# A change to a kernel

A Trainium2 kernel in raw Bass. Each change is traced through the code before it is run; then its result is given, and at the end why.

## The inputs

From the reference program:

~~~python
D_MODEL = 1024
BATCH = 1
SEQ = 256
DEPTH = 2
D_MIX = D_MODEL
D_CONV = D_MIX // 4
D_POOL = D_MIX // 4
D_ATTN = D_MIX // 2
N_HEADS = 4
HEAD_DIM = D_ATTN // (2 * N_HEADS)
V_DIM = 2 * HEAD_DIM
CONV_WIDTH = 31
POOL_WINDOWS = (2, 4, 8, 16)
N_POOL_GROUPS = len(POOL_WINDOWS)
POOL_GROUP_DIM = D_POOL // N_POOL_GROUPS
D_FF = 256 * ((8 * D_MODEL // 3 + 255) // 256)
D_IN = 2 * D_CONV + D_POOL + 3 * D_ATTN
Q_BLOCK = 128
NORM_EPS = 1e-6
GRID_W = 64
CTX_LEN = 256
N_EVEN = (DEPTH + 1) // 2
N_ODD = DEPTH // 2
EPS = 1e-6
FOURIER_GROUPS = 4
FOURIER_GROUP_DIM = 128
FOURIER_WIDTH = FOURIER_GROUPS * FOURIER_GROUP_DIM
CONV_GROUPS = 4
CONV_WIDTH_2 = 512
CONV_K = 3
EVEN_IN = FOURIER_WIDTH + 3 * CONV_WIDTH_2
EVEN_OUT = FOURIER_WIDTH + CONV_WIDTH_2
N_HEADS_2 = 16
N_KV_HEADS = 4
GQA_GROUP = N_HEADS_2 // N_KV_HEADS
HEAD_DIM_2 = 64
Q_DIM = N_HEADS_2 * HEAD_DIM_2
KV_DIM = N_KV_HEADS * HEAD_DIM_2
QKV_OUT = Q_DIM + 2 * KV_DIM
WINDOW = 128
ATT_BLOCK = 128
def setup_inputs(seed=0):
    out = dict(first_inputs(seed))
    for name, value in second_inputs(seed + 1).items():
        if name != "x":
            out[name + "_2"] = value
    return out
def setup_inputs(seed=0):
    import zlib
    import numpy as np
    out = dict(_drawn_inputs(seed))
    spreads = {}
    factors = {'ffn1_norm': 2.698,
     'conv_dw_bias': 2.738,
     'conv_ln_gain': 4.008,
     'conv_ln_bias': 4.471,
     'q_norm': 3.2,
     'k_norm': 3.308,
     'attn_subln': 3.243,
     'ffn2_norm': 3.976,
     'ctx_2': 2.675,
     'b_mod_2': 2.793,
     'norm_mix_g_2': 4.798,
     'norm_ffn_g_2': 12.941,
     'q_norm_g_2': 45.084,
     'k_norm_g_2': 51.369,
     'sink_logit_2': 8.0,
     'b_router_g_2': 34.945,
     'b_router_e_2': 50.732}
    for name, (base, spread) in spreads.items():
        noise = np.random.default_rng([zlib.crc32(name.encode()), seed]).standard_normal(out[name].shape)
        drawn = base * np.exp(spread * noise) if base else spread * noise
        out[name] = __import__('jax').numpy.asarray(drawn.astype(out[name].dtype))
    for name, factor in factors.items():
        out[name] = (out[name] * factor).astype(out[name].dtype)
    return out
~~~

## The kernel

This version passes the check below. Parts that the changes do not touch are left out, as marked.

~~~python
from contextlib import ExitStack
import concourse.bass as bass
import numpy as np
from concourse import mybir
ALU = mybir.AluOpType
ACT = mybir.ActivationFunctionType
X = mybir.AxisListType.X
F32 = mybir.dt.float32
F32R = mybir.dt.float32r
U32 = mybir.dt.uint32
I32 = mybir.dt.int32
P = 128
D = 1024
KD = D // P
SEQ = 256
DEPTH = 2
RAW = 4
RAW_UP = 6
SPLIT = 3
PC = 256
BANK = 512
# ... lines 22 to 30 stand in the diff
HD = 64
CONV_W = 31
PAD = CONV_W // 2
EXPERTS = 32
GROUPS = 4
PER_GROUP = EXPERTS // GROUPS
NLOG = GROUPS + EXPERTS
# ... lines 38 to 44 left out
def panel_plan():
    base, g = {}, 0
    stages = []
    for l in range(DEPTH):
        stages += [(f"ffn{2 * l}", 3 * FF_UNITS), (f"in{l}", 9), (f"out{l}", 4), (f"ffn{2 * l + 1}", 3 * FF_UNITS)]
    stages += [("even", 8), ("even_out", 4), ("moe0", 6 * EXPERTS), ("extra0", 6 * EXTRA[0]),
               ("odd", 6), ("odd_out", 4), ("moe1", 6 * EXPERTS), ("extra1", 6 * EXTRA[1])]
# ... lines 52 to 89 left out
def build(nc, A, out):
    G0 = panel_plan()
    _, CA = const_table()
    lam_init = [0.8 - 0.6 * float(np.exp(-0.3 * l)) for l in range(DEPTH)]
    slopes = [float(np.exp2(np.float32(-8.0 * (h + 1) / HEADS))) for h in range(HEADS)]
    mod_dram = nc.dram_tensor("mod_rows", (2, 2 * 6 * D), F32, kind="Internal").ap()
    h_dram = nc.dram_tensor("router_rows", (4 * P, D), F32, kind="Internal").ap()
    y_dram = nc.dram_tensor("expert_rows", (BLOCKS[0] * P, D), F32, kind="Internal").ap()
    R0, R1, R2, R3 = 0, 4096, 4096 + 3072, 4096 + 3072 + 3456
    with ExitStack() as ctx:
        def sb(name, shape, dt=F32):
            return ctx.enter_context(nc.sbuf_tensor(name, shape, dt))
        def sem(name):
            return ctx.enter_context(nc.semaphore(name))
        raw = sb("raw", [P, RAW, KD * PC])
        w_hi = sb("w_hi", [P, SPLIT, KD * PC], F32R)
        w_lo = sb("w_lo", [P, SPLIT, KD * PC], F32R)
        t_hi = sb("t_hi", [P, T_COLS], F32R)
        t_lo = sb("t_lo", [P, T_COLS], F32R)
        xres = sb("x_rows", [P, 4, D])
        W = sb("work", [P, R3 + 6144])
# ... lines 111 to 121 stand in the diff
        std = sb("std", [P, 64])
        rs = sb("rstd", [P, 64])
        var = sb("variance", [P, 64])
        rt = sb("rstd_error", [P, 64])
        slot_id = sb("slot_of_token", [P, 4, 2], U32)
        gates = sb("gates", [P, 2, 4])
        table = sb("token_of_slot", [P, BLOCKS[0]], U32)
        table_col = sb("token_of_slot_col", [P, 2], U32)
        extra_id = sb("extra_expert", [P, 8], I32)
        ps = ctx.enter_context(nc.psum_tensor("ps", [P, 8, BANK], F32))
        psf = ps[:, :, :].rearrange("p b c -> p (b c)")
        def k(name):
            a, n = CA[name]
            return K[:, a:a + n]
        def w(a, n):
            return W[:, a:a + n]
        ident, tri, iota = k("ident"), k("tri"), k("iota")
        hrow = w(R0, 4096).rearrange("p (t d) -> p t d", t=4)
        def gain(n):
            return w(R3 + 1024 if n < 7 else R1 + 1024 if n == 7 else R1 + 2048, D)
# ... lines 142 to 146 left out
        up = w(R2, 512).rearrange("p (t n) -> p t n", t=2)
        dT = w(R2 + 512, 512).rearrange("p (c n) -> p c n", c=2)
        sqt = w(R2 + 1024, 1024)
        qn = w(R2 + 2048, 1024)
# ... lines 151 to 162 left out
        osq = w(R2 + 1024, 512)
        on = w(R2 + 1536, 512)
# ... lines 165 to 174 stand in the diff
        a_rows = w(R0, 2048).rearrange("p (t n) -> p t n", t=4)
        pt = w(R0 + 2048, 1024).rearrange("p (b n) -> p b n", b=2)
# ... lines 177 to 181 left out
        prod = w(R2, 1024)
# ... lines 183 to 190 left out
        sq2 = w(R2, 2048)
# ... lines 192 to 198 left out
        yg = [w(a, 2048).rearrange("p (c n) -> p c n", c=2) for a in (R0, R0 + 2048, R1, R2)]
        def r(at, *shape):
            v = w(R2 + at, int(np.prod(shape)))
# ... lines 202 to 204 left out
        r_logit = r(0, 4, NLOG)
# ... lines 206 to 231 left out
        r_inf = r(2072, 2, 4)
# ... lines 233 to 240 stand in the diff
        panel_done = sem("panel_done")
        x_landed = sem("x_landed")
        const_landed = sem("const_landed")
# ... lines 244 to 249 stand in the diff
        gain_landed = sem("gain_landed")
# ... lines 251 to 259 left out
        act_ready = sem("activated_ready")
        x_ready = sem("residual_ready")
# ... lines 262 to 323 left out
        xg_landed = [[sem(f"gathered_{m}_{i}") for i in range(2)] for m in range(DEPTH)]
# ... lines 325 to 343 left out
        gain_src = []
# ... lines 345 to 350 left out
        def expert_layer(p):
            for m, end in ((0, G0["odd"]), (1, 1 << 30)):
                if G0[f"moe{m}"] <= p < end:
                    return m
        def slot(p):
            m = expert_layer(p)
            if m is not None:
                p0 = G0[f"moe{m}"]
                x = (p - p0) % (SPLIT + 1)
                if x == SPLIT:
                    return T(AT + 512, KD * PC)
                p = p0 + x
            return w_hi[:, p % SPLIT, :], w_lo[:, p % SPLIT, :]
        def raw_slot(p):
            m = expert_layer(p)
            if m is None:
                skipped = (6 * EXPERTS + 6 * EXTRA[0]) // RAW if p >= G0["odd"] else 0
                return raw[:, p % RAW, :], landed[p % RAW], 16 * (p // RAW + 1 - skipped)
            y = p - G0[f"moe{m}"]
            x = y % RAW_UP
            at = raw[:, (p - y + x) % RAW, :] if x < RAW else w(R3 + (x - RAW) * KD * PC, KD * PC)
            return at, expert_landed[x], 16 * (BLOCK_BASE[m] + y // RAW_UP + 1)
        def hi3(pair):
            return [v.rearrange("p (k n) -> p k n", k=KD) for v in pair]
        def hi3_down(pair):
# ... lines 376 to 393 stand in the diff
                return wt.rearrange("(k p) n -> p k n", p=P)[:, :, bass.ds(c0, PC)]
# ... lines 395 to 407 stand in the diff
                    load(p0 + 3 * u - 1, p0 + j, cols(wg, u * PC))
                    load(p0 + 3 * u, p0 + j + 1, cols(wu, u * PC))
# ... lines 410 to 419 stand in the diff
                for j, c0 in enumerate(starts):
                    p = G0[name] + j
                    load(p, p, cols(wt, c0))
            for l in range(DEPTH):
                ffn(2 * l, A["ffn1_w_gate"][l], A["ffn1_w_up"][l], A["ffn1_w_down"][l])
                panels(f"in{l}", A["w_in"][l], range(0, 9 * PC, PC))
                panels(f"out{l}", A["w_out"][l], range(0, 4 * PC, PC))
                ffn(2 * l + 1, A["ffn2_w_gate"][l], A["ffn2_w_up"][l], A["ffn2_w_down"][l])
            def moe(m):
                p0 = G0[f"moe{m}"]
                w1, w3, w2 = (A[n][m].rearrange("e a b -> (e a) b") for n in ("w1_2", "w3_2", "w2_2"))
                def up(wt, e, half):
                    return wt.rearrange("(k p) n -> p k n", p=P)[:, bass.ds(e * KD, KD), half * PC:(half + 1) * PC]
                def dn(e, half):
                    return rows(w2, e * 4 + 2 * half)
                def unit(e, half, p, j, e_prev):
                    load(p, j, up(w1, e, half))
                    load(p + 1, j + 1, up(w3, e, half))
                    load(p + 2, j + 2, dn(e_prev, 1 - half), True)
                load(p0, p0, up(w1, 0, 0))
                load(p0 + 1, p0 + 1, up(w3, 0, 0))
                def two_experts(i, j, units=(1, 2, 3, 4)):
                    for v in units:
                        unit(2 * i + v // 2, v % 2, p0 + 12 * i + 3 * v - 1, j + 3 * v - 1, 2 * i + (v - 1) // 2)
                two_experts(0, p0)
                with sp.Fori(1, EXPERTS // 2 - 1) as i:
# ... lines 446 to 449 left out
                sp.wait_ge(table_ready, m + 1)
                used = sp.value_load(extra_used[0:1, 0:1], min_val=0, max_val=EXTRA[m])
                with sp.Fori(0, EXTRA[m] // 2) as i:
                    for v in range(2):
# ... lines 454 to 463 left out
                        with sp.Else():
                            for x in range(6):
                                _, landed_in, count = raw_slot(js[x])
                                sp.wait_ge(landed_in, count - 16 + 32 * i)
                                sp.sem_inc(landed_in, 16)
            panels("even", A["w_in_even_2"][0], range(0, 8 * PC, PC))
            panels("even_out", A["w_out_even_2"][0], range(0, 4 * PC, PC))
            moe(0)
            panels("odd", A["w_qkv_2"][0], range(0, 6 * PC, PC))
            panels("odd_out", A["w_o_2"][0], range(0, 4 * PC, PC))
            moe(1)
        @block.tensor
        def _(pe):
# ... lines 477 to 482 left out
            def norm_T(n):
                nt = NORMS[n]
                pe.wait_ge(row_ready, TILE0[n + 1])
                for j in range(2 * nt):
                    for q in range(4):
                        kk, t = (2 * j + q // 2, q % 2) if nt == 2 else (j, q)
# ... lines 489 to 520 stand in the diff
                                mm = product(ps[:, 4 + 2 * par + c, half * PC:(half + 1) * PC],
                                             at(wt, slice(None), kk, slice(c * P, (c + 1) * P)),
# ... lines 523 to 529 stand in the diff
                        for t in range(2):
                            for half in range(2):
                                mm = product(ps[:, 2 * t + half, :], T(AT + (2 * par + c) * 256 + t * P, P),
                                             at(wt, slice(None), c, slice(half * BANK, (half + 1) * BANK)),
                                             start and c == 0, stop and c == 1)
                    mm.then_inc(panel_done, 1)
                gate_up(0, 0, 0)
                gate_up(1, 2, 1)
                ffn_down(0, p0 + 4, 4, 0, start=True)
# ... lines 539 to 546 stand in the diff
            def mix1(l):
                n = 4 * l + 1
# ... lines 549 to 556 stand in the diff
                                         at(hi3(slot(p + b)), slice(None), kk, slice(c * P, (c + 1) * P)),
                                         T(kk * 256, 256), kk == 0, kk == KD - 1)
# ... lines 559 to 645 left out
                for q in range(4):
                    rows_product(G0[f"out{l}"] + q, lambda kk, t: T(2048 + kk * 256 + t * P, P), 2,
                                 lambda t: ps[:, 2 * t + q // 2, (q % 2) * 256:(q % 2) * 256 + 256])
            for l in range(DEPTH):
# ... lines 650 to 657 left out
            def even():
                p = G0["even"]
                norm_T(8)
                pe.wait_ge(hT_lo, BANK0[9])
# ... lines 662 to 668 stand in the diff
                                         T(kk * 512, 512), kk == 0, kk == KD - 1)
                    mm.then_inc(panel_done, 1)
# ... lines 671 to 680 left out
                def along_seq(i):
                    s, grp = divmod(i, 4)
# ... lines 683 to 702 left out
                for q in range(4):
                    rows_product(G0["even_out"] + q, lambda kk, t: T(kk * 512 + t * P, P),
                                 4, lambda t: ps[:, 2 * t + q // 2, (q % 2) * 256:(q % 2) * 256 + 256])
            def moe(m):
                nt, n = TILES[m], 9 + 2 * m
# ... lines 708 to 713 stand in the diff
                        for kk in range(KD):
                            mm = pe.matmul(ps[:, 0, t * NLOG:(t + 1) * NLOG], lhs(kk, t)[part].bitcast(F32),
                                           router_w[:, m, kk, :], start=kk == 0 and part == 0,
                                           stop=kk == KD - 1 and part == 1)
# ... lines 718 to 729 left out
                def turn(b, par):
                    pe.wait_ge(xg_landed[m][par], 8 * (b - par) + 16)
                    for kk in range(KD):
# ... lines 733 to 739 stand in the diff
                                     at(wt, slice(None), kk, slice(None)), kk == 0, kk == KD - 1)
                    mm.then_inc(panel_done, 1)
                def turn_act(b, half):
                    pe.wait_ge(mact_ready, 2 * (b0 + b) + half + 1)
                    for c in range(2):
# ... lines 745 to 751 stand in the diff
                        pe.wait_ge(y_dve, b0 + b)
                    wt = hi3_down(slot(j))
                    for c in range(2):
                        for h in range(2):
                            mm = product(ps[:, 6 + h, :], T(AT + half * 256 + c * P, P),
                                         at(wt, slice(None), c, slice(h * BANK, (h + 1) * BANK)),
# ... lines 758 to 805 left out
            def odd():
# ... lines 807 to 859 left out
                for q in range(4):
                    rows_product(G0["odd_out"] + q, lambda kk, t: T(kk * 256 + t * P, P), 2,
# ... lines 862 to 864 left out
            odd()
            moe(1)
        @block.scalar
        def _(act):
            def load(dst, src, s):
                act.dma_start(dst, src).then_inc(s, 16)
            def consts(name):
                a, n = CA[name]
                return A["consts"][:, a:a + n]
            def split(p, j=None, i12=0):
                j = p if j is None else j
                m = expert_layer(j)
                src, landed_in, count = raw_slot(j)
                act.wait_ge(landed_in, count + (16 * 12 // (RAW if m is None else RAW_UP)) * i12)
                if m is not None and j >= G0[f"moe{m}"] + SPLIT:
                    act.wait_ge(panel_done, p - SPLIT)
# ... lines 881 to 891 stand in the diff
            act.wait_ge(ones_ready, 1)
            for half in range(2):
# ... lines 894 to 912 stand in the diff
                act.activation(std[:, 63:64], eps[:, 0:1], ACT.Sqrt)
                if n in (0, 8):
                    act.wait_ge(x_landed, 16 if n == 0 else 32)
                if n:
                    act.wait_ge(x_ready, n)
                for t in range(nt // 2, nt):
                    act.activation(hrow[:, t, :], xres[:, t, :], ACT.Square, scale=D ** -0.5, accum_out=ss[:, t:t + 1])
# ... lines 920 to 922 left out
                if n in (3, 7):
                    act.wait_ge(x_ready, 4 if n == 3 else 8)
                if mid is not None:
                    split(mid)
                for j in range(2 * NORMS[n]):
                    act.wait_ge(tr_ready, BANK0[n] + j + 1)
                    act.copy(t_hi[:, j * BANK:(j + 1) * BANK], ps[:, j, :]).then_inc(hT_hi, 1)
                if n < 7:
                    load(gain(n + 1), gain_src[n + 1].partition_broadcast(P), gain_landed)
            def ffn(f):
                p0 = G0[f"ffn{f}"]
                def unit(u, par, i=0, v=0):
                    split(p0 + 3 * u + 2, p0 + 3 * v + 2, i)
                    act.wait_ge(panel_done, p0 + 3 * u + 1 if v else p0 + 2)
                    act.activation(sg1[:, 2 * par:2 * par + 2, :], ps[:, 4 + 2 * par:6 + 2 * par, 0:256], ACT.Tanh,
                                   scale=0.5).then_inc(silu_ready, 1)
                    if v < 10:
                        split(p0 + 3 * u + 3, p0 + 3 * v + 3, i)
                        split(p0 + 3 * u + 4, p0 + 3 * v + 4, i)
                unit(0, 0)
                with act.Fori(0, 2) as i:
                    for v in range(1, 5):
                        unit(4 * i + v, v % 2, i, v)
                unit(9, 1, v=9)
                unit(10, 0, v=10)
                split(p0 + 33)
# ... lines 949 to 954 stand in the diff
                               scale=0.5).then_inc(sig_ready, 1)
                split(p + 4)
                act.wait_ge(panel_done, p + 3)
                act.copy(w(R2, 512), ps[:, 2, :]).then_inc(up_ready, 1)
# ... lines 959 to 961 left out
                act.activation(sqt, psf[:, 3 * BANK:5 * BANK], ACT.Square).then_inc(sq_ready, 1)
# ... lines 963 to 967 left out
                act.activation(sqt, psf[:, 5 * BANK:7 * BANK], ACT.Square).then_inc(sq_ready, 1)
                act.wait_ge(dps_ready, l + 1)
                act.copy(w(R2 + 512, 512), ps[:, 2, :]).then_inc(dT_ready, 1)
# ... lines 971 to 1008 left out
                for i in range(9):
# ... lines 1010 to 1018 left out
                    if i == 8:
                        act.wait_ge(ln_ready, l + 1)
                        for c in range(2):
                            cc = 2 * CONV_W + 2
                            act.activation(ystage[:, c * 256:(c + 1) * 256], conv_acc[:, c, :], ACT.Silu,
# ... lines 1024 to 1030 left out
            def spread_rows(l, v, dst, streams, landed_in):
                for s in streams:
                    a = (6 * l + v) * D
                    load(dst[:, s, :], mod_dram[s, a:a + D].partition_broadcast(P), landed_in)
            def norm_rows(n):
                l, v = divmod(n - 8, 2)
                streams = (0, 1)[:NORMS[n] // 2]
                load(gain(n), gain_src[n].partition_broadcast(P), modb_landed)
                spread_rows(l, 3 * v + 1, sc_rows, streams, modb_landed)
                spread_rows(l, 3 * v, sh_rows, streams, modb_landed)
            for l in range(DEPTH):
                norm(4 * l)
                ffn(2 * l)
                norm(4 * l + 1, mid=G0[f"in{l}"] + 2)
# ... lines 1045 to 1050 stand in the diff
                ffn(2 * l + 1)
                norm(4 * l + 3)
            def even():
                p = G0["even"]
                norm(8, mid=p + 2)
                act.wait_ge(tr_ready, BANK0[9])
                load(w(R0 + 3072, 1024), consts("dft_l"), dftl_landed)
# ... lines 1058 to 1074 left out
                def chan_copy(i):
                    s, grp = divmod(i, 4)
# ... lines 1077 to 1087 left out
            def moe(m):
# ... lines 1089 to 1091 left out
                act.wait_ge(x_ready, 9 + 2 * m)
# ... lines 1093 to 1100 left out
                def rows_hi(b, par):
                    act.wait_ge(xgt_ready, b0 + b + 1)
                    for h in range(2):
                        act.copy(t_hi[:, par * 1024 + h * BANK:par * 1024 + (h + 1) * BANK], ps[:, h, :]).then_inc(xgT_hi, 1)
# ... lines 1105 to 1110 left out
                def out_rows(b, par, done, first=False):
# ... lines 1112 to 1114 left out
                    act.copy(ysb[:, par, 0:BANK], ps[:, 6, :]).then_inc(y_act, 1)
# ... lines 1116 to 1149 left out
                with act.Fori(0, EXTRA[m] // 2) as i:
                    for v in range(2):
# ... lines 1152 to 1165 left out
                        with act.Else():
# ... lines 1167 to 1170 left out
                            act.sem_inc(maT_hi, 2)
                            act.sem_inc(y_act, 1)
# ... lines 1173 to 1179 stand in the diff
                for t in range(nt):
                    act.wait_ge(yg_landed[t], 32 * (m + 1))
                    y1 = yg[t][:, 0, :]
                    act.activation(y1, y1, ACT.Copy, scale=gates[:, 0, t:t + 1]).then_inc(y1_ready, 1)
            def odd():
                p = G0["odd"]
                act.wait_ge(x_ready, 10)
# ... lines 1187 to 1189 left out
                load(w(R3 + 3072, 512), consts("window"), dftl_landed)
# ... lines 1191 to 1194 left out
                act.activation(sq2, psf[:, 0:4 * BANK], ACT.Square).then_inc(sq_ready, 1)
# ... lines 1196 to 1232 left out
                for b in range(4):
                    act.copy(t_hi[:, b * BANK:(b + 1) * BANK], ps[:, 4 + b, :]).then_inc(ao_hi, 1)
# ... lines 1235 to 1245 left out
        def _(dve):
# ... lines 1247 to 1250 left out
            def split(p, j=None):
                j = p if j is None else j
                dve.wait_ge(w_hi_ready, p + 1)
                hi, lo = slot(j)
                rest(lo, raw_slot(j)[0], hi).then_inc(w_ready, 1)
# ... lines 1256 to 1267 left out
            def rstd(a, b, scale, ready, count):
                dve.wait_ge(ready, count)
                dve.tensor_scalar(var[:, a:b], ss[:, a:b], scale, EPS, ALU.mult, ALU.add)
                dve.reciprocal(rs[:, a:b], std[:, a:b])
# ... lines 1272 to 1295 stand in the diff
                    dve.tensor_tensor_reduce(hrow[:, t, :], xres[:, t, :], xres[:, t, :], 1 / D, 0.0,
                                             ALU.mult, ALU.add, ss[:, t:t + 1])
                dve.drain().then_inc(ms_ready, 1)
                if n < 8:
                    dve.wait_ge(gain_landed, 16 * (n + 1))
                if modulated:
                    dve.wait_ge(modb_landed, MODB[n - 8])
                    for s in range(nt // 2):
                        dve.scalar_tensor_tensor(sc_rows[:, s, :], sc_rows[:, s, :], 1.0, gain(n), ALU.add, ALU.mult)
                rstd(0, nt, 1.0, std_ready, n + 1)
                for t in range(nt):
# ... lines 1307 to 1311 left out
                    else:
                        h = dve.scalar_tensor_tensor(dst, xres[:, t, :], rs[:, t:t + 1], gain(n), ALU.mult, ALU.mult)
                        if rows_out:
                            h.then_inc(row_ready, 1)
                if not rows_out:
                    dve.drain().then_inc(x_ready, 1)
            def hT_rest(n, mid=None):
                if mid is not None:
                    split(mid)
                for j in range(2 * NORMS[n]):
                    dve.wait_ge(hT_hi, BANK0[n] + j + 1)
                    a = slice(j * BANK, (j + 1) * BANK)
                    rest(t_lo[:, a], ps[:, j, :], t_hi[:, a]).then_inc(hT_lo, 1)
            def residual(last_panel, scale):
                dve.wait_ge(panel_done, last_panel)
                for t in range(2):
                    dve.scalar_tensor_tensor(xres[:, t, :], psf[:, 2 * t * BANK:(2 * t + 2) * BANK], scale,
                                             xres[:, t, :], ALU.mult, ALU.add)
# ... lines 1330 to 1337 stand in the diff
                    dve.drain()
                    hi, lo = (t.rearrange("p (c n) -> p c n", c=2) for t in T(AT + par * 512, 512))
                    dve.tensor_copy(hi, g)
                    dve.drain()
                    rest(lo, g, hi).then_inc(act_ready, 1)
                    if v < 10:
# ... lines 1344 to 1353 stand in the diff
                residual(p0 + 33, 0.5)
# ... lines 1355 to 1364 left out
                                         ALU.mult, ALU.mult).then_inc(qkn_ready, 1)
# ... lines 1366 to 1371 stand in the diff
                dve.wait_ge(sig_ready, l + 1)
# ... lines 1373 to 1378 left out
                head_norm(psf[:, 3 * BANK:5 * BANK], qn, 16, r1[:, 0:HD], HD ** -0.5, 2 * l + 1, p + 8)
                split(p + 9)
                dve.drain()
                head_norm(psf[:, 5 * BANK:7 * BANK], kn, 16, r1[:, HD:2 * HD], 1.0, 2 * l + 2, p + 10)
# ... lines 1383 to 1474 left out
            def gated_residual(last_panel, nt, gate_rows):
# ... lines 1476 to 1482 left out
                dve.drain().then_inc(x_ready, 1)
# ... lines 1484 to 1538 left out
            def moe(m):
# ... lines 1540 to 1666 left out
                def out_rows(b, par, done, first=False):
# ... lines 1668 to 1670 left out
                    dve.tensor_copy(ysb[:, par, BANK:2 * BANK], ps[:, 7, :]).then_inc(y_dve, 1)
# ... lines 1672 to 1700 left out
                with dve.Fori(0, EXTRA[m] // 2) as i:
                    for v in range(2):
# ... lines 1703 to 1716 left out
                        with dve.Else():
                            dve.drain()
                            dve.sem_inc(w_ready, 6)
# ... lines 1720 to 1736 left out
                dve.drain().then_inc(x_ready, 1)
# ... lines 1738 to 1757 left out
            def odd():
# ... lines 1759 to 1834 left out
        def _(pool):
            def moe(m):
# ... lines 1837 to 1853 left out
                with pool.Fori(0, EXTRA[m] // 2) as i:
# ... lines 1855 to 1860 left out
                for t in range(nt):
                    for kk in range(2):
                        pool.indirect_dma_start(out=yg[t][:, kk, :], out_offset=None, in_=y_dram,
                                                in_offset=bass.IndirectOffsetOnAxis(ap=slot_id[:, t, kk:kk + 1], axis=0)
                                                ).then_inc(yg_landed[t], 16)
            def conv(l):
# ... lines 1867 to 1878 left out
                    pool.drain()
# ... lines 1880 to 1887 stand in the diff
          "ffn2_norm", "ffn2_w_gate", "ffn2_w_up", "ffn2_w_down", "post_norm", "ctx_2", "w_mod_2", "b_mod_2",
          "norm_mix_g_2", "norm_ffn_g_2", "w_in_even_2", "w_out_even_2", "w_qkv_2", "w_o_2", "w1_2", "w3_2", "w2_2"]
def kernel(**inputs):
# ... lines 1891 to 1896 left out
    L = DEPTH
# ... lines 1898 to 1906 left out
    a["cond_cols"] = np.ascontiguousarray(
        np.stack([I["c_2"][0], I["c_ctx_2"]]).reshape(2, KD, P).transpose(2, 1, 0))
    a["router_w"] = np.ascontiguousarray(
        np.concatenate([I["w_router_g_2"], I["w_router_e_2"]], axis=2).reshape(L, KD, P, NLOG).transpose(2, 0, 1, 3))
# ... lines 1911 to 1913 left out
    a["consts"] = const_table()[0]
# ... lines 1915 to 1922 left out
~~~

## The check

Each version is built for the chip and then run in the instruction-level simulator with its race detector on. The run must end, and the outputs must be finite and agree with the reference within bounds. A version can fail by a data race, a semaphore race, a deadlock, NaN or inf, wrong values, a read of memory that it has not written, or a refusal by the build. The simulator fills memory that was never written with NaN and refuses most reads of bytes that still belong to an earlier tile.

## Change 1, to the kernel above

~~~diff
--- before.py
+++ after.py
@@ -22,9 +22,8 @@
 AT = 2048
 T_COLS = AT + 512 + KD * PC
 FF = 2816
-MOD_COLS = 2048
-MOD_GROUPS = 2 * 6 * D // MOD_COLS
-MOD_PANELS = KD * MOD_GROUPS
+MOD_COLS = 3072
+MOD_Q = MOD_COLS // 4
 FF_UNITS = FF // PC
 EPS = 1e-6
 HEADS = 4
@@ -111,11 +110,11 @@
         K = sb("consts", [P, CA["resident"][1]])
         ones = sb("ones", [P, P])
         ones_c = sb("ones_over_256", [P, P])
-        router_w = sb("router_w", [P, DEPTH, KD, NLOG])
+        early = sb("mod_sums_then_router_w", [P, MOD_Q])
+        router_w = early[:, 0:DEPTH * KD * NLOG].rearrange("p (l k n) -> p l k n", l=DEPTH, k=KD)
         router_b = sb("router_b", [P, DEPTH, NLOG])
         rows2 = sb("rows2", [P, 2 * HD + HEADS2])
         conv2_w = sb("conv2_w", [P, 4, 3])
-        cond = sb("cond", [P, KD, 2])
         extra_used = sb("extra_blocks", [1, 8], I32)
         eps = sb("eps", [P, 1])
         ss = sb("sum_squares", [P, 64])
@@ -165,10 +164,8 @@
         cols1 = sb("cols1", [P, DEPTH, 2 * CONV_W + 8])
         lam = sb("lam", [P, 8])
         m1 = sb("row_stats", [P, 2, 8])
-        def modrow(q):
-            return W[32 * q:32 * q + 2, 0:MOD_GROUPS * BANK].rearrange("p (g n) -> p g n", g=MOD_GROUPS)
-        def mod_quarter(flat, q):
-            return flat.rearrange("s (g q n) -> q s g n", q=4, n=BANK)[q]
+        mod_raw = w(R2, MOD_COLS)
+        cond = w(R2 + MOD_COLS, KD * 32).rearrange("p (k m) -> p k m", k=KD)
         sc_rows = w(R3, 2048).rearrange("p (s d) -> p s d", s=2)
         sh_rows = w(R3 + 2048, 2048).rearrange("p (s d) -> p s d", s=2)
         g_rows = w(R3 + 4096, 2048).rearrange("p (s d) -> p s d", s=2)
@@ -233,8 +230,9 @@
         r_blk = r(2080, 8, 40)
         r_onehot = r(2400, 8, P)
         landed = [sem(f"raw_landed_{i}") for i in range(RAW)]
-        mod_landed = [sem(f"mod_landed_{i}") for i in range(RAW)]
-        mod_done = sem("mod_panel_done")
+        mod_landed = sem("mod_panel_landed")
+        mod_free = sem("mod_slot_free")
+        router_landed = sem("router_w_landed")
         expert_landed = [sem(f"expert_raw_landed_{i}") for i in range(RAW_UP)]
         w_hi_ready = sem("w_hi_ready")
         w_ready = sem("w_ready")
@@ -244,6 +242,8 @@
         cond_landed = sem("cond_landed")
         bmod_landed = sem("bmod_landed")
         ones_ready = sem("ones_ready")
+        cond_zero = sem("cond_cleared")
+        ident_landed = sem("resident_consts_landed")
         cond_ready = sem("cond_ready")
         mod_copied = sem("mod_copied")
         mod_stored = sem("mod_stored")
@@ -376,18 +376,19 @@
             return [v.rearrange("p (k n) -> p k n", k=2) for v in pair]
         def T(a, n):
             return t_hi[:, a:a + n], t_lo[:, a:a + n]
-        CONST_DMAS = 11
+        CONST_DMAS = 9
         block = ctx.enter_context(nc.Block())
         @block.sync
         def _(sp):
             def load(p, j, src, down=False):
                 m = expert_layer(j)
                 if m is None or j < G0[f"moe{m}"] + RAW:
-                    sp.wait_ge(w_ready, p + 1)
+                    if j >= RAW:
+                        sp.wait_ge(w_ready, p - RAW + 1)
                 elif j < G0[f"moe{m}"] + RAW_UP:
                     sp.wait_ge(row_ready, TILE0[10 + 2 * m])
                 else:
-                    sp.wait_ge(w_ready, RAW + p - RAW_UP + 1)
+                    sp.wait_ge(w_ready, p - RAW_UP + 1)
                 dst, landed_in, _ = raw_slot(j)
                 sp.dma_start(dst.rearrange("p (k n) -> p k n", k=2 if down else KD), src).then_inc(landed_in, 16)
             def cols(wt, c0):
@@ -395,13 +396,10 @@
             def rows(wt, k0):
                 return wt.rearrange("(k p) n -> p k n", p=P)[:, bass.ds(k0, 2), :]
             sp.dma_start(xres[:, 0:2, :], A["x"][0].rearrange("(t p) d -> p t d", p=P)).then_inc(x_landed, 16)
-            for i in range(MOD_PANELS):
-                g, kk = divmod(i, KD)
-                l, c0 = divmod(g * MOD_COLS, 6 * D)
-                if i >= RAW:
-                    sp.wait_ge(mod_done, i - RAW + 1)
-                sp.dma_start(raw[:, i % RAW, :], A["w_mod_2"][l][kk * P:(kk + 1) * P, c0:c0 + MOD_COLS]
-                             ).then_inc(mod_landed[i % RAW], 16)
+            def mod_load(f, kk):
+                l, c0 = divmod(f * MOD_COLS, 6 * D)
+                sp.wait_ge(mod_free, KD * f + kk + 1)
+                sp.dma_start(mod_raw, A["w_mod_2"][l][bass.ds(kk * P, P), c0:c0 + MOD_COLS]).then_inc(mod_landed, 16)
             def ffn(f, wg, wu, wd):
                 p0 = G0[f"ffn{f}"]
                 def unit(u, j):
@@ -410,10 +408,13 @@
                     load(p0 + 3 * u + 1, p0 + j + 2, rows(wd, u * 2 - 2), True)
                 load(p0, p0, cols(wg, 0))
                 load(p0 + 1, p0 + 1, cols(wu, 0))
+                unit(1, 2)
+                if f % 2:
+                    sp.wait_ge(x_ready, 2 * f)
                 with sp.Fori(0, 2) as i:
                     for v in range(4):
-                        unit(4 * i + 1 + v, 3 * v + 2)
-                unit(9, 26)
+                        unit(4 * i + 2 + v, 3 * v + 5)
+                        mod_load(f, 4 * i + v)
                 unit(10, 29)
                 load(p0 + 32, p0 + 32, rows(wd, 20), True)
             def panels(name, wt, starts):
@@ -489,32 +490,31 @@
                         mm = pe.transpose(ps[:, j, q * P:(q + 1) * P], hrow[:, t, kk * P:(kk + 1) * P], ident)
                     mm.then_inc(tr_ready, 1)
             def rows_product(p, lhs, nt, out_at):
-                pe.wait_ge(w_ready, RAW + p + 1)
+                pe.wait_ge(w_ready, p + 1)
                 wt = hi3(slot(p))
                 for t in range(nt):
                     for kk in range(KD):
                         mm = product(out_at(t), lhs(kk, t), at(wt, slice(None), kk, slice(None)), kk == 0, kk == KD - 1)
                 mm.then_inc(panel_done, 1)
-            pe.wait_ge(cond_ready, 1)
-            for i in range(MOD_PANELS):
-                g, kk = divmod(i, KD)
-                pe.wait_ge(mod_landed[i % RAW], 16 * (i // RAW + 1))
-                if kk == 0 and g >= 2:
-                    pe.wait_ge(mod_copied, g - 1)
-                for q in range(4):
-                    mm = pe.matmul(ps[32 * q:32 * q + 2, g % 2, :], cond[:, kk, :], raw[:, i % RAW, q * BANK:(q + 1) * BANK],
-                                   start=kk == 0, stop=kk == KD - 1)
-                mm.then_inc(mod_done if i < MOD_PANELS - RAW else w_ready, 1)
-            pe.wait_ge(mod_copied, MOD_GROUPS)
-            pe.wait_ge(const_landed, 16 * CONST_DMAS)
-            pe.wait_ge(ones_ready, 1)
+            pe.wait_ge(ident_landed, 16)
+            def mod_product(f, u, kk, bank):
+                pe.wait_ge(act_ready, FF_UNITS * f + u)
+                pe.wait_ge(mod_landed, 16 * (KD * f + kk) + 16)
+                for a, n in ((0, BANK), (BANK, MOD_Q - BANK)):
+                    for q in range(4):
+                        mm = pe.matmul(ps[32 * q:32 * q + 32, bank + a // BANK, 0:n], cond[:, bass.ds(kk, 1), :],
+                                       mod_raw[:, q * MOD_Q + a:q * MOD_Q + a + n], start=True, stop=True)
+                mm.then_inc(mod_free, 1)
             def ffn(f, n):
                 p0 = G0[f"ffn{f}"]
                 pe.wait_ge(hT_lo, BANK0[n + 1])
-                def gate_up(u, j, par):
+                pe.wait_ge(cond_ready, 1)
+                def gate_up(u, j, par, kk=None):
                     for half in range(2):
+                        if half and kk is not None:
+                            mod_product(f, u, kk, 6 - 2 * par)
                         p = p0 + (3 * u - 1 if j else 0) + half
-                        pe.wait_ge(w_ready, RAW + p + 1)
+                        pe.wait_ge(w_ready, p + 1)
                         wt = hi3(slot(p0 + j + half))
                         for c in range(2):
                             for kk in range(KD):
@@ -523,7 +523,7 @@
                                              T(kk * 256, 256), kk == 0, kk == KD - 1)
                         mm.then_inc(panel_done, 1)
                 def ffn_down(u, p, j, par, start=False, stop=False):
-                    pe.wait_ge(w_ready, RAW + p + 1)
+                    pe.wait_ge(w_ready, p + 1)
                     pe.wait_ge(act_ready, FF_UNITS * f + u + 1)
                     wt = hi3_down(slot(p0 + j))
                     for c in range(2):
@@ -539,8 +539,9 @@
                 with pe.Fori(0, 4) as i:
                     for v in range(2):
                         u = 2 * i + 2 + v
-                        gate_up(u, 5 + 3 * v, v)
+                        gate_up(u, 5 + 3 * v, v, 2 * i + v)
                         ffn_down(u - 1, p0 + 3 * u + 1, 7 + 3 * v, 1 - v)
+                        pe.wait_ge(mod_copied, KD * f + 2 * i + v + 1)
                 gate_up(10, 29, 0)
                 ffn_down(9, p0 + 31, 31, 1)
                 ffn_down(10, p0 + 32, 32, 0, stop=True)
@@ -549,8 +550,10 @@
                 p = G0[f"in{l}"]
                 hT = lambda kk, t: T(kk * 256 + t * P, P)
                 pe.wait_ge(hT_lo, BANK0[n + 1])
+                if l == 0:
+                    pe.wait_ge(const_landed, 16 * CONST_DMAS)
                 for b in range(2):
-                    pe.wait_ge(w_ready, RAW + p + b + 1)
+                    pe.wait_ge(w_ready, p + b + 1)
                     for c in range(2):
                         for kk in range(KD):
                             mm = product(ps[:, b, c * 256:(c + 1) * 256],
@@ -662,7 +665,7 @@
                 for half in range(2):
                     rows_product(p + half, hT4, 4, lambda t: ps[:, t, half * 256:half * 256 + 256])
                 def chans(pp, b0):
-                    pe.wait_ge(w_ready, RAW + pp + 1)
+                    pe.wait_ge(w_ready, pp + 1)
                     for c in range(2):
                         for kk in range(KD):
                             mm = product(ps[:, b0 + c, :], at(hi3(slot(pp)), slice(None), kk, slice(c * P, (c + 1) * P)),
@@ -708,6 +711,7 @@
                 nb, b0, p0, q0 = BLOCKS[m], BLOCK_BASE[m], G0[f"moe{m}"], G0[f"extra{m}"]
                 norm_T(n)
                 pe.wait_ge(hT_lo, BANK0[n + 1])
+                pe.wait_ge(router_landed, 16)
                 lhs = hT4 if nt == 4 else hT2t
                 for t in range(nt):
                     for part in range(2):
@@ -733,7 +737,7 @@
                         mm = pe.transpose(psf[:, kk * P:(kk + 1) * P], xg[:, par, kk * P:(kk + 1) * P], ident)
                     mm.then_inc(xgt_ready, 1)
                 def wide(p, j, par, half, which):
-                    pe.wait_ge(w_ready, RAW + p + 1)
+                    pe.wait_ge(w_ready, p + 1)
                     wt = hi3(slot(j))
                     for kk in range(KD):
                         mm = product(ps[:, 2 + half, which * PC:(which + 1) * PC], T(par * 1024 + kk * P, P),
@@ -745,7 +749,7 @@
                         mm = pe.transpose(ps[:, 4 + half, c * P:(c + 1) * P], am[:, half, c * P:(c + 1) * P], ident)
                     mm.then_inc(mat_ready, 1)
                 def moe_down(p, j, b, half, first=False):
-                    pe.wait_ge(w_ready, RAW + p + 1)
+                    pe.wait_ge(w_ready, p + 1)
                     pe.wait_ge(maT_lo, 2 * (b0 + b) + half + 1)
                     if half == 0 and not first:
                         pe.wait_ge(y_act, b0 + b)
@@ -881,11 +885,10 @@
                 elif not isinstance(p, int) or p >= SPLIT:
                     act.wait_ge(panel_done, p - SPLIT + 1)
                 act.copy(slot(j)[0], src).then_inc(w_hi_ready, 1)
-            load(cond[:, :, :], A["cond_cols"], cond_landed)
-            for q in range(4):
-                flat = A["b_mod_2"].rearrange("l v -> (l v)").partition_broadcast(2)
-                load(modrow(q), mod_quarter(flat, q), bmod_landed)
-            load(K[:, :], consts("resident"), const_landed)
+            load(K[:, :], consts("resident"), ident_landed)
+            load(gain(0), gain_src[0].partition_broadcast(P), gain_landed)
+            act.wait_ge(cond_zero, 2)
+            load(cond[:, :, 0:2], A["cond_cols"], cond_landed)
             load(w(R3 + 2048, 512), consts("ndist"), const_landed)
             load(xres[:, 2:4, :].rearrange("p a b -> p (a b)"), consts("band"), const_landed)
             load(w(R3 + 2560, 1024), A["rows1"].partition_broadcast(P), const_landed)
@@ -894,19 +897,13 @@
                 load(pool_bd[64 * half:64 * half + 64, :, :, 64 * half:64 * half + 64].rearrange("p l c n -> p (l c) n"),
                      A["pool_w"].rearrange("l (c h) i o -> h i (l c) o", h=2)[half], const_landed)
             load(cols1[:, :, :], A["cols1"], const_landed)
-            load(router_w[:, :, :, :], A["router_w"], const_landed)
             load(router_b[:, :, :].rearrange("p l n -> p (l n)"), A["router_b"].partition_broadcast(P), const_landed)
             load(rows2[:, :], A["rows2"].partition_broadcast(P), const_landed)
             load(conv2_w[:, :, :], A["conv2_cols"], const_landed)
             act.wait_ge(cond_landed, 16)
-            act.activation(cond[:, :, :], cond[:, :, :], ACT.Silu).then_inc(cond_ready, 1)
+            act.activation(cond[:, :, 0:2], cond[:, :, 0:2], ACT.Silu).then_inc(cond_ready, 1)
             split(0)
             split(1)
-            act.wait_ge(mod_copied, MOD_GROUPS)
-            for q in range(4):
-                load(mod_quarter(mod_dram, q), modrow(q), mod_stored)
-            act.wait_ge(mod_stored, 64)
-            load(gain(0), gain_src[0].partition_broadcast(P), gain_landed)
             act.dma_start(y_dram[EXPERTS * P:, :], A["w_out"][0][0:EXTRA[0] * P, :]).then_inc(extra_filled, 16)
             def norm(n, mid=None):
                 nt = {8: 4, 9: 4, 10: 4}.get(n, 2)
@@ -949,6 +946,8 @@
                 split(p0 + 34)
             def mix1(l):
                 p = G0[f"in{l}"]
+                if l == 0:
+                    act.wait_ge(const_landed, 16 * CONST_DMAS)
                 split(p + 3)
                 act.wait_ge(panel_done, p + 2)
                 act.activation(sig, ps[:, 1, :].rearrange("p (c n) -> p c n", c=2), ACT.Tanh,
@@ -1045,6 +1044,7 @@
                 mix1(l)
                 norm(4 * l + 2, mid=G0[f"ffn{2 * l + 1}"] + 1)
                 if l == 1:
+                    act.wait_ge(mod_stored, 64 * 2)
                     load(xres[:, 2:4, :], A["ctx_2"][0].rearrange("(t p) d -> p t d", p=P), x_landed)
                     norm_rows(8)
                     spread_rows(0, 2, g_rows, (0, 1), gate_landed)
@@ -1173,7 +1173,8 @@
                             act.wait_ge(y_stored[v], 8 * (b0 + b - v))
                             act.sem_inc(y_stored[v], 16)
                 if m == 0:
-                    act.wait_ge(w_ready, RAW + G0["odd"])
+                    act.wait_ge(w_ready, G0["odd"])
+                    act.wait_ge(mod_stored, 64 * 4)
                     norm_rows(10)
                     split(G0["odd"])
                     split(G0["odd"] + 1)
@@ -1272,24 +1273,15 @@
                 dve.drain()
                 newton(rs[:, a:b], var[:, a:b], rt[:, a:b])
                 dve.drain()
+            dve.memset(early[:, :], 0.0).then_inc(cond_zero, 1)
+            dve.memset(cond[:, :, :], 0.0).then_inc(cond_zero, 1)
             dve.memset(eps[:, :], EPS)
             dve.memset(ones_c[:, :], 1 / 256)
             dve.memset(w(R3 + 3584, 512), 0.0)
             dve.memset(ones[:, :], 1.0).then_inc(ones_ready, 1)
-            dve.wait_ge(bmod_landed, 64)
-            for g in range(MOD_GROUPS):
-                if g < MOD_GROUPS - 1:
-                    dve.wait_ge(mod_done, KD * (g + 1))
-                else:
-                    dve.wait_ge(w_ready, RAW)
-                for q in range(4):
-                    row = modrow(q)[:, g, :]
-                    add = dve.tensor_tensor(row, row, ps[32 * q:32 * q + 2, g % 2, :], ALU.add)
-                add.then_inc(mod_copied, 1)
+            dve.drain().then_inc(mod_free, 1)
             split(0)
             split(1)
-            dve.wait_ge(mod_stored, 64)
-            dve.wait_ge(const_landed, 16 * CONST_DMAS)
             dve.wait_ge(x_landed, 16)
             def norm(n, nt, modulated=False, rows_out=True):
                 for t in range(nt // 2):
@@ -1330,8 +1322,14 @@
                 dve.drain().then_inc(x_ready, 1)
             def ffn(f):
                 p0 = G0[f"ffn{f}"]
+                def mod_add(kk, bank):
+                    dve.wait_ge(mod_free, KD * f + kk + 2)
+                    dve.tensor_tensor(early[:, :], early[:, :], psf[:, bank * BANK:bank * BANK + MOD_Q],
+                                      ALU.add).then_inc(mod_copied, 1)
                 def unit(u, par, v):
                     split(p0 + 3 * u + 2, p0 + 3 * v + 2)
+                    if 2 <= v <= 9:
+                        mod_add(u - 2, 6 - 2 * par)
                     dve.wait_ge(silu_ready, FF_UNITS * f + u + 1)
                     g = sg1[:, 2 * par:2 * par + 2, :]
                     silu_times(g, g, ps[:, 4 + 2 * par:6 + 2 * par, 0:256], ps[:, 4 + 2 * par:6 + 2 * par, 256:512])
@@ -1344,10 +1342,11 @@
                         split(p0 + 3 * u + 3, p0 + 3 * v + 3)
                         split(p0 + 3 * u + 4, p0 + 3 * v + 4)
                 unit(0, 0, 0)
+                unit(1, 1, 1)
+                dve.wait_ge(bmod_landed, 64 * (f + 1))
                 with dve.Fori(0, 2) as i:
-                    for v in range(1, 5):
+                    for v in range(2, 6):
                         unit(4 * i + v, v % 2, v)
-                unit(9, 1, 9)
                 unit(10, 0, 10)
                 split(p0 + 33)
                 split(p0 + 34)
@@ -1366,6 +1365,9 @@
             def mix1(l):
                 p = G0[f"in{l}"]
                 r1 = rows1[:, l, :]
+                if l == 0:
+                    dve.wait_ge(ident_landed, 16)
+                    dve.wait_ge(const_landed, 16 * CONST_DMAS)
                 dve.memset(zpad[:, :, 0:PAD], 0.0)
                 dve.memset(zpad[:, :, PAD + SEQ:], 0.0)
                 split(p + 3)
@@ -1880,8 +1882,30 @@
                 bias = cols1[:, l, 2 * CONV_W:2 * CONV_W + 2].unsqueeze(2).to_broadcast([P, 2, SEQ])
                 pool.tensor_tensor(conv_acc, conv_acc, bias, ALU.add)
                 pool.drain().then_inc(conv_ready, 1)
+            def mod_bias(f):
+                l, c0 = divmod(f * MOD_COLS, 6 * D)
+                for q in range(4):
+                    pool.dma_start(early[32 * q:32 * q + 2, :],
+                                   A["b_mod_2"][l, c0 + q * MOD_Q:c0 + (q + 1) * MOD_Q].partition_broadcast(2)
+                                   ).then_inc(bmod_landed, 16)
+            def mod_store(f):
+                pool.wait_ge(mod_copied, KD * (f + 1))
+                for q in range(4):
+                    a = f * MOD_COLS + q * MOD_Q
+                    pool.dma_start(mod_dram[:, a:a + MOD_Q], early[32 * q:32 * q + 2, :]).then_inc(mod_stored, 16)
+                pool.wait_ge(mod_stored, 64 * (f + 1))
+            pool.wait_ge(cond_zero, 2)
+            mod_bias(0)
+            mod_store(0)
+            mod_bias(1)
             conv(0)
+            mod_store(1)
+            mod_bias(2)
+            mod_store(2)
+            mod_bias(3)
             conv(1)
+            mod_store(3)
+            pool.dma_start(router_w, A["router_w"]).then_inc(router_landed, 16)
             moe(0)
             moe(1)
 INPUTS = ["x", "ffn1_norm", "ffn1_w_gate", "ffn1_w_up", "ffn1_w_down", "mix_norm", "w_in", "pool_w", "w_out",
~~~

### Trace

1. The diff, in order.
- Constants: `MOD_COLS` 2048→3072, `MOD_Q`=768.
- Buffers: `early` [128,768] holds the modulation sums, then `router_w`; `cond` and `mod_raw` become views of `W`.
- Semaphores: one `mod_landed`, plus `mod_free`, `router_landed`, `cond_zero`, `ident_landed`; `CONST_DMAS` 11→9.
- sync: load thresholds lose `RAW`; `mod_load` enters the ffn loop; `unit(1, 2)` is peeled.
- tensor: the prologue goes; `mod_product` enters `gate_up`; `w_ready` waits lose `RAW`; const and router waits move.
- scalar: load order, const waits, `mod_stored` waits of 128 and 256.
- vector: memsets, `mod_add`, loop bounds 2..5, const waits.
- gpsimd: bias DMAs, stores, the router load.

2. Layout. R2=7168 and R3=10624. `mod_raw` covers columns 7168..10239, `cond` 8×32=256 covers 10240..10495, so both stay below R3. `router_w` needs 2·8·36=576 of 768 columns. Growth is 768·4−2304−64=704 bytes per partition; some sizes are left out, so the total cannot be formed. Semaphores: five leave (four `mod_landed`, `mod_done`), five arrive.

3. `w_ready`. Formerly the PE gave it `RAW` increments from the last modulation panels. Now only splits and the `Else` credits printed raise it, so panel p is ready at p+1. All printed PE waits use `p + 1`. The loader's `p + 1` becomes `p - RAW + 1`, and the expert form becomes `p - RAW_UP + 1`: both are the old value less 4. For ffn0, j=4 waits for 1, and j<4 needs no wait because nothing precedes it in `raw`. Waits on left-out lines are not visible.

4. Loader sequence. Loop trip i=0,v=0 is `unit(2, 5)`: panels p0+5,6,7. The last, i=1,v=3, is u=9, j=14; actual panels are 26..28, and 26−14=12 is a multiple of 4 and 3, so slots agree. Then `unit(10, 29)`. Each panel is loaded once, in order.

5. Is `mod_raw` overwritten while in use? `mod_load(f,kk)` waits `mod_free` ≥ 8f+kk+1. The vector drain gives the first 1; each PE product gives one. For f=0,kk=0 the wait is 1; f=0,kk=7 waits 8, after product 6; f=1,kk=0 waits 9, after product 7. The PE waits `mod_landed` ≥ 16(8f+kk)+16, and only one load is ever in flight, so partial DMA counts from two transfers cannot mix, a danger the Trainium skill describes under DMA semaphores. The vector increment precedes any PE one, since no product can land before it.

6. Does the mix stage collide with `mod_raw`? `up`, `dT`, `sqt`, `qn`, `osq`, `on` lie in R2..R2+3071. ACT's first write to `up` waits `panel_done` p+3, after the PE's ffn products. Going back, f=1 waits `x_ready` ≥ 2 and f=3 waits 6: ffn0 gives 1, the mix residual 2, ffn1 3, the post norm 4, ffn2 5, mix 6. Those match. Before f=2 the printed R2 users are idle. `cond` at R2+3072..3327 must outlive the first mix; every printed mix view ends at R2+3072. `r_onehot` reaches R2+3424, but only in the expert layers. Views on left-out lines such as `kn` cannot be checked.

7. Who writes `cond`? The vector engine clears all 32 columns, `cond_zero` 2 releases ACT, which loads columns 0:2, applies Silu and signals `cond_ready`; the PE waits it in `ffn`. So columns 2..31 are zeros, and a 32-row product writes all 128 partitions over four q. No unwritten PSUM row reaches `mod_add`.

8. PSUM banks. `gate_up(u)` with par=u%2 uses 4+2par and 5+2par. The product uses 6−2par (512 columns) and 7−2par (256). At u=2 those are banks 6,7, holding unit 1. Are they read still? `pe.wait_ge(act_ready, FF_UNITS * f + u)` asks for 2, so units 0 and 1 are activated, after both the ACT tanh and the vector product. Next, `gate_up(3)` writes banks 6,7, but `mod_copied` ≥ 1 comes before. At u=9, kk=7, banks 4,5 are used, and `mod_copied` ≥ 8 precedes `gate_up(10, 29, 0)`. The Trainium skill says `first_mm` clears one bank in the quadrants written; each q has its own quadrant, and the two column pieces have their own banks, all with start and stop, so no group is broken.

9. Can the engines deadlock? The PE in u=3 needs kk=1. The loader has issued p0+10 after `w_ready` ≥ p0+7, panel p0+6, which the vector engine splits in unit 1 after its activation. `mod_load` 1 needs product 0, in u=2, whose panels (through p0+7) are already issued. ACT's split of p0+3u+2 needs `panel_done` p0+3u, raised by half 0 before the product. The vector split comes next, then `mod_add` waits 8f+kk+2, raised by the product. Half 1 then needs panel p0+3u, split in unit u−1. The chain is acyclic. For odd f, the wait on `x_ready` follows panel p0+4, beyond what the mix's printed splits need.

10. Vector trips: units 0 and 1, loop u=4i+v for v=2..5 gives 2..9, then 10. `mod_add(u-2)` gives kk 0..7. Parity v%2 equals u%2. One PSUM and one SBUF input is legal.

11. gpsimd: bias(f) lands in rows 32q, 32q+1; the vector engine waits 64(f+1). Store waits `mod_copied` 8(f+1), then `mod_stored` 64(f+1) before the next bias. Order store0, conv0, store1, store2, conv1, store3 follows the ffn and mix order. Other rows stay zero. Address f·3072+q·768 matches l·6144+c0+q·768. ACT reads layer 0 after 128 and layer 1 after 256. The router load follows 256, and the PE waits `router_landed`.

12. Constants: ndist, band, rows1, two pool_w, cols1, router_b, rows2, conv2 make 9. PE, ACT and vector wait them at the first mix; before it the printed PE work needs only `ident`, which has its own wait. The removed PE `ones_ready` wait is covered, since the PE later waits vector increments that follow the memset and its drain. `eps` for ACT is still behind `ones_ready`.

13. Operands. `cond[:, bass.ds(kk, 1), :]` is a [128,1,32] stationary view at a register offset, aligned to fp32, with output partitions at 32q. The Trainium skill allows element-aligned starts and column tiles at 0/32/64/96; it states no refusal of a register offset there.

14. Weighing: no fault follows from the printed lines. The riskiest access is the product writing the other parity's banks, closed by `pe.wait_ge(act_ready, FF_UNITS * f + u)` on entry and the `mod_copied` wait on exit. What remains is `cond` surviving left-out views and the builder's view of the dynamic stationary operand. The forecast is a pass.

Verdict before the run: it passes the check (chance of passing: 80 in 100).

### Result

The version deadlocked.

~~~text
DeadlockException: Deadlock detected!
simulate(): machine quiescent with 42 timeline(s) still parked — deadlock:
  core 0 I-10974: parked on SemWait { wait: SyncWait { sync_type: semaphore, id: 115, ant_name: Some("panel_done"), wait_mode: sem_ge_imm, wait_value: Some(2), wait_reg: None }, receive_overhead_ns: 8 }
  core 0 I-13455: parked on SemWait { wait: SyncWait { sync_type: semaphore, id: 135, ant_name: Some("silu_ready"), wait_mode: sem_ge_imm, wait_value: Some(1), wait_reg: None }, receive_overhead_ns: 7 }
  core 0 I-16895: parked on SemWait { wait: SyncWait { sync_type: semaphore, id: 124, ant_name: Some("mod_copied"), wait_mode: sem_ge_imm, wait_value: Some(8), wait_reg: None }, receive_overhead_ns: 8 }
  core 0 I-1700: parked on SemWait { wait: SyncWait { sync_type: semaphore, id: 104, ant_name: Some("mod_panel_landed"), wait_mode: sem_ge_imm, wait_value: Some(128), wait_reg: None }, receive_overhead_ns: 29 }
[cut]
~~~

## Trying a fix

The printed part of the message has ACT parked on `panel_done` 2 and the vector engine on `silu_ready` 1, both in unit 0, gpsimd on `mod_copied` 8 in `mod_store(0)`, and the PE on `mod_panel_landed` 128; the rest is cut. The PE's count is 16·7+16, so kk is 7. In `gate_up(u, j, par, kk=None)` the loop `for kk in range(KD)` of half 0 rebinds the parameter to 7. At half 1 `kk is not None` holds even for `gate_up(0, 0, 0)`, and `mod_product` waits for the eighth load. The loader's second modulation load needs a `mod_free` that only a product gives. The added parameter set this off. A repair must keep the caller's index, or None, across half 0. Renaming the parameter does so and leaves the matmul loop alone; no other printed function repeats the slip.

~~~diff
--- before.py
+++ after.py
@@ -510,8 +510,8 @@
                 pe.wait_ge(hT_lo, BANK0[n + 1])
                 pe.wait_ge(cond_ready, 1)
-                def gate_up(u, j, par, kk=None):
+                def gate_up(u, j, par, mod_kk=None):
                     for half in range(2):
-                        if half and kk is not None:
-                            mod_product(f, u, kk, 6 - 2 * par)
+                        if half and mod_kk is not None:
+                            mod_product(f, u, mod_kk, 6 - 2 * par)
                         p = p0 + (3 * u - 1 if j else 0) + half
                         pe.wait_ge(w_ready, p + 1)
~~~

Units 0, 1 and 10 now issue no product, and units 2 to 9 pass indices 0 to 7, matching eight loads, eight `mod_add` calls and the `mod_copied` waits. No count or space total moves. The run first reaches the register-offset read of `cond` and the reuse of `early` and `mod_raw`, so a fault hidden there, or an overlap with a left-out view of `W`, could now show. The printed orders close, which favours a pass. Chance of passing: 77 in 100.

The patched version was refused by the build.

~~~text
AssertionError: a register-held lhsT / LDWEIGHTS address is not supported with float32 operands
  line 654, in _: ffn(2 * l, 4 * l)
  line 542, in ffn: gate_up(u, 5 + 3 * v, v, 2 * i + v)
  line 515, in gate_up: mod_product(f, u, mod_kk, 6 - 2 * par)
  line 505, in mod_product: mm = pe.matmul(ps[32 * q:32 * q + 32, bank + a // BANK, 0:n], cond[:, bass.ds(kk, 1), :],
~~~

### A second try, on top of the first

The first try's cause stands as far as the run goes: its rename was traced without complaint, and the build now refuses a line that the deadlocked version never built this way. There kk had become the integer 7, so the address of `cond[:, bass.ds(kk, 1), :]` was a constant. With the rename, `gate_up(u, 5 + 3 * v, v, 2 * i + v)` passes an index built on i of `pe.Fori(0, 4)`, and `mod_product` hands a register-held stationary address to a float32 matmul, which the message excludes. A repair needs a constant `cond` slice per product. Unrolling these four PE trips supplies it with no new buffer or semaphore. `cond[:, kk, :]` is the removed prologue's form. No other printed float32 matmul takes its stationary operand from a loop register.

~~~diff
--- before.py
+++ after.py
@@ -503,5 +503,5 @@
                 for a, n in ((0, BANK), (BANK, MOD_Q - BANK)):
                     for q in range(4):
-                        mm = pe.matmul(ps[32 * q:32 * q + 32, bank + a // BANK, 0:n], cond[:, bass.ds(kk, 1), :],
+                        mm = pe.matmul(ps[32 * q:32 * q + 32, bank + a // BANK, 0:n], cond[:, kk, :],
                                        mod_raw[:, q * MOD_Q + a:q * MOD_Q + a + n], start=True, stop=True)
                 mm.then_inc(mod_free, 1)
@@ -537,5 +537,5 @@
                 gate_up(1, 2, 1)
                 ffn_down(0, p0 + 4, 4, 0, start=True)
-                with pe.Fori(0, 4) as i:
+                for i in range(4):
                     for v in range(2):
                         u = 2 * i + 2 + v
~~~

Every index in `gate_up`, `ffn_down` and `mod_product` becomes an integer, so no stationary address rests on a register. The PE meets the same units, slots, banks and counts in the same order; slots repeat every 3 panels and each former trip advanced 6. The PE program grows, which is a modest risk. The simulator has not yet run past unit 0, so a race in `early`, `cond` or `mod_raw` against left-out views may still be hidden. A pass is more likely than not. Chance of passing: 70 in 100.

The patched version passed the check.

The runs bear out both causes: past the rename the build met a register-held address, and with constants the version passes, though the patched version was not run on a chip. The patch cures both faults and adds no order. Eight products per ffn still run between the two halves of `gate_up`; what it gives up is the rolled PE loop, for a longer program. `cond[:, kk, :]` was not tested apart from the unrolling, so it is not proven necessary.

## Why change 1 failed

The first rule is Python's name binding, read from the code: a parameter and a `for` target of one name are one variable. The earlier kernel had the same inner loop in `gate_up`, but no parameter for it to overwrite.

The loader stops even earlier than the second modulation load. `w_ready` stays at 3, and panel 7 needs 7−4+1 = 4, so the first `mod_load` is not issued either. The kernel would hang on a chip too: the wait stands in the program and cannot be satisfied, which the Trainium skill's page on hangs lists as a cause of a hang.

The second rule comes from the build's message: a float32 matmul may not take its stationary operand from a register-held address. The prologue kept to it, since `for i in range(MOD_PANELS)` made the index to `cond` an integer. In the first failing version the rebinding did the same by accident, which hid this fault.

The trace in hindsight. Step 9 went wrong. It took `mod_product` to start at u = 2 with kk 0 to 7, as the caller's `gate_up(u, 5 + 3 * v, v, 2 * i + v)` suggests, and called the chain acyclic. `gate_up` itself was not run for its first call, `gate_up(0, 0, 0)`, though both its inner loop and its test of `kk` are printed in the diff.

Step 5 counts the waits of `mod_load` rightly, but its pairing of them with successive products fails for the same reason: every emitted product had index 7, with extra products at u = 0, 1 and 10. Step 8's wait for `act_ready` 2 holds at u = 2, but that was not the first product; at u = 0 the wait is for 0.

Step 13 took the index to `cond` to be register-held, which was false of the version traced and became true with the rename. It weighed the alignment of the operand and went on because it knew of no refusal; the build refuses it for float32. Step 14 named that operand as a remaining risk, but its "no fault follows from the printed lines" falls with step 9.

The loader's panel sequence in step 4 and the constant count in step 12 hold on recount. So does step 2's layout arithmetic.

To carry over. When a change adds a parameter to a Python helper that emits instructions, check whether a loop in that helper rebinds the name before a later pass reads it, and run the helper by hand for a call that leaves the parameter at its default. When an operand moves into a register loop, check that its kind of operand and dtype may take a register-held address.
